# A change to a kernel

A Trainium2 kernel in raw Bass. Each change is traced through the code before it is run; then its result is given, and at the end why.

## The inputs

From the reference program:

~~~python
D_MODEL = 1024
BATCH = 1
SEQ = 256
DEPTH = 2
CHUNK = 64
HEAD_DIM = 64
QBLOCK = 128
ROPE_THETA = 10000.0
EPS = 1e-6
NEG = -1e30
A_HEADS = 8
IDX_HEADS = 4
IDX_DIM = 64
IDX_TOPK_MAX = 256
B_HEADS = 8
B_PAST_CHUNKS = 8
B_REL_CLIP = 256
C_HEADS = 8
D_HEADS = 8
D_KV_HEADS = 2
D_GROUP = D_HEADS // D_KV_HEADS
D_WINDOW = 128
D_WINDOW_CHUNKS = -(-D_WINDOW // CHUNK)
D_FF = 2816
CONV_WIDTH = 3
N_EVEN = (DEPTH + 1) // 2
N_ODD = DEPTH // 2
EVEN_SPLITS = (A_HEADS * HEAD_DIM, A_HEADS * HEAD_DIM, A_HEADS * HEAD_DIM,
               IDX_HEADS * IDX_DIM, IDX_DIM, IDX_HEADS,
               B_HEADS * HEAD_DIM, B_HEADS * HEAD_DIM, B_HEADS * HEAD_DIM)
ODD_SPLITS = (C_HEADS * HEAD_DIM, C_HEADS * HEAD_DIM, C_HEADS * HEAD_DIM, C_HEADS,
              D_HEADS * HEAD_DIM, D_KV_HEADS * HEAD_DIM, D_KV_HEADS * HEAD_DIM)
EVEN_IN = sum(EVEN_SPLITS)
ODD_IN = sum(ODD_SPLITS)
EVEN_OUT = (A_HEADS + B_HEADS) * HEAD_DIM
DEPTH_2 = 1
CONV_CH = D_MODEL
CONV_K = 31
def setup_inputs(seed=0):
    out = dict(first_inputs(seed))
    for name, value in second_inputs(seed + 1).items():
        if name != "x":
            out[name + "_2"] = value
    return out
def setup_inputs(seed=0):
    import zlib
    import numpy as np
    out = dict(_drawn_inputs(seed))
    spreads = {}
    factors = {'sinks': 8.0,
     'conv_dw_b_2': 8.0,
     'conv_ln_g_2': 3.172,
     'conv_ln_b_2': 26.839,
     'delta_norm_g_2': 3.784,
     'g_pl_2': 23.722,
     'g_pl_proj_2': 9.739,
     'g_ffn_2': 2.715}
    for name, (base, spread) in spreads.items():
        noise = np.random.default_rng([zlib.crc32(name.encode()), seed]).standard_normal(out[name].shape)
        drawn = base * np.exp(spread * noise) if base else spread * noise
        out[name] = jnp.asarray(drawn.astype(out[name].dtype))
    for name, factor in factors.items():
        out[name] = (out[name] * factor).astype(out[name].dtype)
    return out
~~~

## The kernel

This version passes the check below. Parts that the changes do not touch are left out, as marked.

~~~python
from contextlib import ExitStack
import numpy as np
import concourse.bass as bass
from concourse import mybir
ALU = mybir.AluOpType
ACT = mybir.ActivationFunctionType
AX = mybir.AxisListType
F32 = mybir.dt.float32
F32R = mybir.dt.float32r
P = 128
TOK = 256
TT = TOK // P
D = 1024
KT = D // P
# ... lines 15 to 37 left out
    for key, a, n in EVEN_BLOCKS:
# ... lines 39 to 50 left out
        for key, weight, a, b in round_:
# ... lines 52 to 62 left out
def rounds():
# ... lines 64 to 70 left out
    for r in range(HEADS):
        slots = [(("qk", r), "w_in_2", 2048 + r * P, 3072 + r * P)]
# ... lines 73 to 76 left out
OUT_SLOT = (2, 3, 0, 1)
# ... lines 78 to 96 left out
def evens_first(a):
    return np.concatenate([a[..., 0::2], a[..., 1::2]], -1)
def pack_stream(inputs):
    plan = stream_plan()
    out = np.zeros((len(plan), P, SLOT), np.float32)
# ... lines 102 to 124 left out
class Packer:
    def __init__(self):
        self.at, self.parts, self.n = {}, [], 0
    def add(self, name, a):
        a = np.ascontiguousarray(a, np.float32).reshape(P, -1)
        self.at[name] = (self.n, a.shape[1])
        self.n += a.shape[1]
        self.parts.append(a)
    def packed(self):
        return np.concatenate(self.parts, 1), self.at
def constants_1():
    c = Packer()
    p = np.arange(P)[:, None]
    s = np.arange(TOK)[None, :]
    causal, window = [], []
    for t in range(TT):
        w = P * (t + 1)
        q = t * P + p
        causal.append(np.where(s[:, :w] <= q, 0.0, MASKED))
        near = q // 64 - s[:, :w] // 64
        window.append(np.where((near >= 0) & (near <= 2), 0.0, MASKED))
    c.add("causal", np.concatenate(causal, 1))
    c.add("window", np.concatenate(window, 1))
    c.add("upto", np.stack([(t * P + p <= s) for t in range(TT)], 1))
    half = np.arange(0, HD, 2, dtype=np.float32)
    inv = (np.float32(1.0) / (np.float32(10000.0) ** (half / np.float32(HD)))).astype(np.float32)
    ang = (np.arange(TOK, dtype=np.float32)[:, None] * inv[None]).astype(np.float32).astype(np.float64)
    cos, sin = np.cos(ang), np.sin(ang)
    tiled = lambda a: a.reshape(TT, P, HD).transpose(1, 0, 2)
    c.add("cos", tiled(np.concatenate([cos, cos], 1)))
    c.add("sin", tiled(np.concatenate([-sin, sin], 1)))
# ... lines 156 to 163 stand in the diff
    c.add("off", np.where(both(k <= m, k >= m) > 0, 0.0, -1e30))
    for b in [1] + LEVELS:
        joined = (k // (2 * b) == m // (2 * b)) & (k // b != m // b)
        above, below = joined & (k < m), joined & (k > m)
        c.add(f"one_minus_join{b}", (k == m)[:, None, :] - (both(above, below) if b == 1 else both(below, above)))
    c.add("mean", np.full((P, 1), 1.0 / D))
# ... lines 170 to 188 left out
def pack_gains(inputs):
    return np.stack([inputs[n] if i is None else inputs[n][i] for n, i in GAINS])
def pack_rows(inputs):
    return np.concatenate([inputs[n][i].reshape(-1) for n, i, _ in ROWS])[None]
def param_places():
    shapes = {"ffn_conv_w": (2, 3, 2 * FF), "ffn_conv_b": (2, 2 * FF), "qkv_conv_w_2": (1, 5, 3 * D), "conv_dw_w_2": (1, 31, D),
              "conv_dw_b_2": (1, D), "conv_ln_g_2": (1, D), "conv_ln_b_2": (1, D), "delta_norm_g_2": (1, P)}
    empty = {name: np.zeros(shape, np.float32) for name, shape in shapes.items()}
# ... lines 197 to 201 left out
    def one(self, key=0):
        self.values[key] = len(self.values) + 1
        return self.sem, 1
    def at(self, key=0):
        return self.sem, self.counted[key] if self.counted else 1
EVENTS = {
# ... lines 208 to 217 left out
    "norm_high": "the same rounded into xhi",
    "norm_low": "the same's remainders in xlo",
# ... lines 220 to 252 left out
    "gated": "silu of the gate channels",
# ... lines 254 to 256 left out
    "early_copied": "a pair of channel tiles summed token-major copied, (layer, j)",
# ... lines 258 to 262 left out
    "beta_tanh": "tanh of half of beta's input",
# ... lines 264 to 270 left out
    "tanh_made": "tanh for a silu or sigmoid, by name",
    "conv_gated": "silu, doubled",
    "qk_turned": "q and k token-major in bank 2, h",
# ... lines 274 to 278 left out
    "v_turned": "v of heads 2i and 2i + 1 token-major in bank 2",
# ... lines 280 to 312 left out
    "o_final": "outputs normalized and gated in xn, (h, t)",
    "glu_cleared": "zeros around glu's channels",
    "tanh_used": "the doubled product with the sigmoid is written",
    "slot_read_act": "tanh of both gates is written",
# ... lines 317 to 325 left out
    "conv_tanh": "tanh of half, q",
    "conv_silu": "silu, doubled, q",
    "conv_high": "the same rounded into xhi",
    "conv_low": "the same's remainders in xlo",
    "conv_out_read": "product with the gate, of conv_out or delta_out, key of the slot",
    "mix_made": "sum of the two, q",
    "mix_high": "the same rounded into xhi",
    "mix_low": "the same's remainders in xlo",
# ... lines 334 to 341 left out
    "gate_tanh_made": "tanh of half of the gate's input, unit; the output's second half, (final, t)",
# ... lines 343 to 381 left out
                  ("proj", 3, 1): (2, 0), ("proj", 3, 2): (2, 1), ("proj", 5, 1): (4, 0), ("proj", 5, 2): (4, 1),
                  ("proj", 6, 1): (5, 0), ("proj", 6, 2): (5, 1)},
         "odd": {("proj", b + 1, 1 + t): (b, t) for b in range(4) for t in range(TT)}}
# ... lines 385 to 391 stand in the diff
END_SPINS = (5, 8)
TURN_ORDER = {layer: list(turns.values()) for layer, turns in TURNS.items()}
INDEX_AT = {("proj", 2, 1): (0, 1), ("proj", 2, 2): (2, 3), ("proj", 2, 3): (4, 5), ("proj", 3, 0): (6, 7)}
# ... lines 395 to 400 left out
MIX_SLOTS = [("ab", -1, 0)] + [(slot[0], r, 2 * i) for r, slots in enumerate(ROUNDS) for i, slot in enumerate(slots)] \
# ... lines 402 to 405 left out
CONVS = [key for key, _, _ in MIX_SLOTS if key[0] in ("qk", "v")]
ORDINAL_OF_CONV = {key: n for n, key in enumerate(CONVS)}
# ... lines 408 to 413 left out
def tanh_order():
    order = []
    for r in range(len(ROUNDS)):
        for i in range(TICKS):
# ... lines 418 to 420 left out
            if r < HEADS and i == 3:
                order.append(("conv", ("qk", r)))
            if r < HEADS and r % 2 == 0 and i == 5:
                order.append(("conv", ("v", r // 2)))
# ... lines 425 to 427 left out
TANH_OF, TANH_BEFORE, LAST_TANH = tanh_order()
# ... lines 429 to 440 left out
def build(nc, dram, counted, stop=None):
# ... lines 442 to 448 left out
    with ctx:
        S = {name: Event(ctx.enter_context(nc.semaphore(name)), counted.get(name)) for name in EVENTS}
# ... lines 451 to 458 left out
        def sb(name, shape, dt=F32, where=ctx):
            return where.enter_context(nc.sbuf_tensor(name, shape, dt))
# ... lines 461 to 465 left out
        halves = sb("halves", [P, 2, KT * TOK + 64], F32R)
        xhi, xlo = [halves[:, m, 0:KT * TOK].rearrange("p (k c) -> p k c", k=KT) for m in range(2)]
        zhi, zlo = [halves[:, m, 48:48 + KT * TOK].rearrange("p (k c) -> p k c", k=KT) for m in range(2)]
        gain = sb("gain", [P, D])
        ident = sb("ident", [P, P])[:, :]
# ... lines 471 to 519 left out
            forget_row = sb("forget_row", [P, TOK], F32R, area)
        first.close()
        with ExitStack() as area:
# ... lines 523 to 528 stand in the diff
            o_lo = sb("o_lo", [P, KT, TOK], F32R, area)
            twice_b = sb("twice_b", [P, KT], F32, area)
            half_g = sb("half_g", [P, KT], F32, area)
# ... lines 532 to 538 left out
            tanh = sb("tanh", [P, 2, 512], F32, area)
# ... lines 540 to 561 left out
            glu_in = sb("glu_in", [P, 3, TOK + 30], F32, area)
            gts = sb("gts", [P, 2, KT, TOK], F32, area)
            cst2 = sb("cst2", [P, dram["consts2"].shape[1]], F32, area)
            par2 = sb("par2", [P, dram["params2"].shape[1]], F32, area)
            sum_row = sb("sum_row", [P, 4 * P], F32R, area)
            conv_sum = sb("conv_sum", [P, TOK], F32, area)
            gain_5 = gts[:, 1, 0:4, :].rearrange("p k c -> p (k c)")
        with ExitStack() as area:
            sb("space1", [P, 24], F32, area)
            hhi2 = sb("hhi2", [P, FT, TOK], F32R, area)
            hlo2 = sb("hlo2", [P, FT, TOK], F32R, area)
            sg2 = sb("sg2", [P, 2, TOK], F32, area)
# ... lines 574 to 627 left out
        def qk_of(kind, h, t):
            w = P * (t + 1)
            rows_ = slice(base(h), base(h) + HD)
# ... lines 631 to 651 left out
        def tile_logits(t):
            return slice(0, P) if t == 0 else slice(P, 3 * P)
# ... lines 654 to 657 left out
        def gate_columns(unit):
            b, _, c = unit
            return slice(b * 512, (b + 1) * 512) if c is None else slice(b * 512 + c * TOK, b * 512 + (c + 1) * TOK)
# ... lines 661 to 667 left out
        def operand(k):
            if k == "o":
                return o_hi, o_lo
            return (zhi, zlo) if k in (0, 2, 7, "mix") else (xhi, xlo)
        def summed(n, t):
            return S["weights_used"].at(n) if t else S["first_summed"].at(n)
        def slot_read(key):
            if key[0] in ("qk", "v"):
                return S["taps5"].at((key, 1))
            if key[0] == "gates":
                return S["slot_read_act"].at(key)
# ... lines 679 to 684 stand in the diff
            return S["conv_gated"].at(name[1]) if name[0] == "conv" else S["tanh_used"].at(name)
        def channel_tile(key, m):
            return m * HEADS + key[1] if key[0] == "qk" else 2 * HEADS + 2 * key[1] + m
# ... lines 688 to 690 left out
        SHARED_SLOTS = [slot_of[key] for key in [("up0", 1), ("up1", 1), ("qk", 0), ("up2", 1)]
# ... lines 692 to 695 left out
        def _(sp):
            sp.dma_start(gain[0:1, :], dram["gains"][0:1, :]).then_inc(gain_0_loaded, 16)
            for t in range(TT):
                sp.dma_start(x[:, t, 0:D], dram["x"][t * P:(t + 1) * P, :]).then_inc(x_loaded[t], 16)
                if t == 0:
                    sp.dma_start(ident, dram["ident"]).then_inc(ident_loaded, 16)
# ... lines 702 to 705 left out
            for t in range(TT):
                for half in range(2):
                    c = slice(half * 512, (half + 1) * 512)
# ... lines 709 to 712 left out
        def _(pool):
# ... lines 714 to 733 left out
            def deviation_5(t):
                c = slice(t, t + 1)
# ... lines 736 to 742 left out
            def split_shared(key):
                n = slot_of[key]
                pool.wait_ge(*S["weights_high"].at((n, 1)))
                c = slice(0, SLOT // 2)
                pool.tensor_tensor(wlo[:, n % RING, c], raw[:, n % RAW, c], whi[:, n % RING, c].bitcast(F32),
                                   ALU.subtract).then_inc(*S["pool_weights_low"].one((n, 0)))
# ... lines 749 to 788 left out
            for t in range(TT):
                deviation(4, t)
                deviation_5(t)
                if t == 0:
                    split_shared(("qk", 0))
# ... lines 794 to 796 left out
            def prepare(h, i):
                if h >= HEADS:
                    return
                if i == 4:
                    pool.wait_ge(*S["qk_squared"].at((h, 3)))
                    for m in range(2):
                        by = 4.0 * (P if m == 0 else 1)
                        c = slice(m * TT, (m + 1) * TT)
# ... lines 805 to 817 left out
            def split_half(n, half):
                if n in POOL_SLOTS:
                    pool.wait_ge(*S["weights_high"].at((n, half)))
                    c = slice(half * SLOT // 2, (half + 1) * SLOT // 2)
                    pool.tensor_tensor(wlo[:, n % RING, c], raw[:, n % RAW, c], whi[:, n % RING, c].bitcast(F32),
                                       ALU.subtract).then_inc(*S["pool_weights_low"].one((n, half)))
# ... lines 824 to 868 left out
        def _(pe):
# ... lines 870 to 872 left out
            def tokens_in_order(ap):
                return ap.rearrange("p (t b c) -> p t c b", t=TT, b=2)
# ... lines 875 to 902 left out
            def wait_split(k, t, halves=(0, 1)):
                for half in halves:
                    pe.wait_ge(*S["norm_low"].at((k, t, half)))
            def gate_products(unit):
# ... lines 907 to 910 left out
                for half in range(2):
# ... lines 912 to 918 left out
                    for k in range(4):
                        kt = 4 * half + k
# ... lines 921 to 927 left out
            def project(layer, blocks, b, i, norm):
# ... lines 929 to 939 left out
                for k in range(4):
                    if n < 2 and t == 0 and k % 2 == 0:
                        pe.wait_ge(*S["weights_low"].at((n, k // 2)))
                    kt = 4 * half + k
# ... lines 944 to 959 left out
            def index_scores(units):
# ... lines 961 to 964 left out
                for u in units:
                    h, t = index_unit(u)
                    r = slice(base(h), base(h) + HD)
# ... lines 968 to 986 left out
            def attend(layer, s):
                e = head_at(layer, s - 2)
                if e is not None:
# ... lines 990 to 995 left out
                    for j in range(3):
                        last = nc.tensor.transpose(ps[:, 6, j * P:(j + 1) * P], prob[:, e % 3, j * P:(j + 1) * P], ident)
# ... lines 998 to 1016 left out
                for at in (s, s + 1):
                    old, o = bank_before(layer, at)
                    if old == "head":
# ... lines 1020 to 1031 left out
            def out_part(layer, blocks, g, sub):
# ... lines 1033 to 1047 left out
                c = slice(half * 512, (half + 1) * 512)
                for k in range(2):
                    kt = 2 * OUT_SLOT[g] + k
                    last = three(ps[:, sub, :], mhi[:, kt, t * P:(t + 1) * P], mlo[:, kt, t * P:(t + 1) * P],
# ... lines 1052 to 1056 left out
            def down(key, tiles, a_hi, a_lo, ready):
                slots = tiles // 2
                def tile(i, t):
# ... lines 1060 to 1066 left out
                    for half in range(2):
                        c = slice(half * 512, (half + 1) * 512)
                        for k in range(2):
                            kt = 2 * i + k
                            last = three(ps[:, 4 + 2 * t + half, :], a_hi[:, kt, t * P:(t + 1) * P],
                                         a_lo[:, kt, t * P:(t + 1) * P], in_order(wh[:, k, c]), in_order(wl[:, k, c]),
                                         kt == 0, kt == tiles - 1)
# ... lines 1074 to 1083 left out
            def half_slot(key, m, part):
# ... lines 1085 to 1095 left out
                hi, lo = (o_hi, o_lo) if key[0] == "delta_out" else (xhi, xlo)
                for kt in range(part * KT // 2, (part + 1) * KT // 2):
                    if key == ("conv_out", 0) and m == 0 and kt % 2 == 0:
                        pe.wait_ge(*S["conv_low"].at(kt // 2))
                    if key[0] == "z":
                        width = wh.shape[2]
                        last = three(ps[:, o % 2, m * width:(m + 1) * width], xhi[:, kt, m * P:(m + 1) * P],
                                     xlo[:, kt, m * P:(m + 1) * P], in_order(wh[:, kt, :]), in_order(wl[:, kt, :]),
# ... lines 1104 to 1110 stand in the diff
                n = slot_of["ab"]
                if t == 0:
                    wait_low(pe, n)
                wh, wl = used(whi, n), used(wlo, n)
                for kt in range(KT):
                    if kt % 4 == 0:
                        wait_split(5, t, (kt // 4,))
                    last = three(ps[:, 3, t * 32:(t + 1) * 32], xhi[:, kt, t * P:(t + 1) * P], xlo[:, kt, t * P:(t + 1) * P],
                                 wh[:, kt, :], wl[:, kt, :], kt == 0, kt == KT - 1)
# ... lines 1120 to 1136 left out
            def prepare(h, i):
                if h >= HEADS:
                    return
                if i == 3:
                    c = ORDINAL_OF_CONV[("qk", h)]
                    pe.wait_ge(*S["conv_gated"].at(("qk", h)))
                    if h:
                        pe.wait_ge(*S["qk_ratio_made"].at(h - 1))
# ... lines 1145 to 1151 stand in the diff
                    if h:
                        pe.wait_ge(*S["cross_made"].at(h - 1))
                    for m in range(2):
                        for t in range(TT):
                            last = nc.tensor.transpose(ps[:, 3, (2 * m + t) * P:(2 * m + t + 1) * P],
                                                       qk_tok[:, h % 2, m, t, :], ident)
                    last.then_inc(*S["qk_back"].one(h))
                    if h % 2 == 0:
                        c = ORDINAL_OF_CONV[("v", h // 2)]
                        pe.wait_ge(*S["conv_gated"].at(("v", h // 2)))
# ... lines 1162 to 1168 stand in the diff
                        pe.wait_ge(*S["v_made"].at(h // 2))
                    if h == 0:
                        pe.wait_ge(*S["rows_low"].at("mixer"))
# ... lines 1172 to 1187 left out
            def level_turn(h):
# ... lines 1189 to 1191 left out
                for y in range(4):
                    last = nc.tensor.transpose(ps[:, 4, y * P:(y + 1) * P], inv_t[:, h % 2, y, :].bitcast(F32), ident)
# ... lines 1194 to 1371 left out
            for li, (layer, blocks) in enumerate(LAYERS):
# ... lines 1373 to 1393 left out
                down(f"down{li}", FT, hhi, hlo, lambda kt: pe.wait_ge(*S["hidden_low"].at((li, kt))))
# ... lines 1395 to 1424 left out
            down("mix_out", KT, zhi, zlo, lambda kt: pe.wait_ge(*S["mix_low"].at(kt // 2)))
# ... lines 1426 to 1434 left out
            down("down2", FT, hhi2, hlo2, lambda kt: pe.wait_ge(*S["hidden_low"].at((2, kt))))
# ... lines 1436 to 1452 left out
        def _(act):
            split_to = [0]
            def split(last):
                while split_to[0] <= min(last, len(plan) - 1):
# ... lines 1457 to 1460 left out
                    act.activation(used(whi, n), used(raw, n), ACT.Copy).then_inc(*S["weights_high"].one((n, 1)))
                    split_to[0] += 1
            def split_half(n, half):
# ... lines 1464 to 1467 left out
                act.activation(whi[:, n % RING, c], raw[:, n % RAW, c], ACT.Copy).then_inc(*S["weights_high"].one((n, half)))
# ... lines 1469 to 1517 left out
            def split_first(n, half):
                if half == 0:
                    act.wait_ge(weights_loaded[n], 16)
                k = slice(2 * half, 2 * half + 2)
                act.activation(used(whi, n)[:, k, :], used(raw, n)[:, k, :], ACT.Copy)\
                    .then_inc(*S["weights_high"].one((n, half)))
                split_to[0] = n + 1
            def round_turned(k, parts=((0, 0), (0, 1), (1, 0), (1, 1))):
                for t, half in parts:
                    act.wait_ge(*S["norm_turned"].at((k, t, half)))
                    act.activation(operand(k)[0][:, 4 * half:4 * half + 4, t * P:(t + 1) * P],
                                   ps[:, 4 + 2 * t + half, :].rearrange("p (i c) -> p i c", i=4), ACT.Copy,
                                   scale=par_at("delta_norm_g_2", 0) if k == "o" else 1.0)\
                        .then_inc(*S["norm_high"].one((k, t, half)))
            def copy_block(layer, blocks, b, t):
# ... lines 1533 to 1540 left out
                act.activation(dst, ps[:, proj_bank(b, t), :], ACT.Copy).then_inc(*S["copied"].one((layer, b, t)))
            def copy_turned(layer, blocks, b, t):
# ... lines 1543 to 1546 left out
                act.activation(dst[:, 0:tiles, t * P:(t + 1) * P],
                               ps[:, 3, 0:tiles * P].rearrange("p (i c) -> p i c", i=tiles), ACT.Copy)\
# ... lines 1549 to 1562 left out
            def forget_high():
                act.wait_ge(*S["rows_summed"].at("odd"))
                act.wait_ge(*S["rows_cleared"].at("odd"))
                act.activation(forget_row[0:8, :], ps[0:8, 6, 0:TOK], ACT.Copy).then_inc(*S["rows_high"].one("odd"))
            def attend(layer, s):
                e = head_at(layer, s - 2)
                if e is not None:
# ... lines 1570 to 1572 left out
                    act.activation(probT[:, e % 4, :], ps[:, 6, 0:3 * P], ACT.Copy).then_inc(*S["probs_copied"].one((layer, e)))
                p = pair_at(layer, s - 3)
                if p is not None:
                    act.wait_ge(*S["values_done"].at((layer, p)))
                    act.activation(mhi[:, mixed_tile(p), :], ps[:, 7, p % 2 * TOK:(p % 2 + 1) * TOK], ACT.Copy)\
# ... lines 1578 to 1589 left out
            def copy_early(li):
                for j in range(EARLY):
# ... lines 1592 to 1594 left out
                    act.activation(xn[:, 0, j * 512:(j + 1) * 512], ps[:, j, :], ACT.Copy).then_inc(*S["early_copied"].one((li, j)))
            def up(li):
                copy_early(li)
                act.wait_ge(params_loaded, 16)
                for j in range(FT + 2):
# ... lines 1600 to 1610 left out
                    if 1 <= j < FT + 1:
                        i = j - 1
                        act.wait_ge(*S["taps_done"].at((li, i, 0)))
                        act.activation(sg[:, i % 2, :], cv[:, i % 2, 0, :], ACT.Silu).then_inc(*S["gated"].one((li, i)))
                    if j >= 2:
                        i = j - 2
                        act.wait_ge(*S["hidden"].at((li, i)))
                        act.activation(hhi[:, i, :], hf[:, i % 2, :], ACT.Copy).then_inc(*S["hidden_high"].one((li, i)))
            def up2():
                copy_early(2)
                for j in range(FT + 1):
                    if j < FT:
# ... lines 1623 to 1627 left out
                        act.activation(sg2[:, j % 2, :], ps[:, up_bank(j), 0:TOK], ACT.Silu).then_inc(*S["gated"].one((2, j)))
                    if j >= 1:
                        i = j - 1
                        act.wait_ge(*S["hidden"].at((2, i)))
                        act.activation(hhi2[:, i, :], hf2[:, i % 2, :], ACT.Copy).then_inc(*S["hidden_high"].one((2, i)))
                act.wait_ge(*S["p_turned"].at())
                act.activation(phi[:, :, :], ps[:, up_bank(FT - 2), :].rearrange("p (k c) -> p k c", k=2), ACT.Copy)\
                    .then_inc(*S["p_high"].one())
            def evacuate(key):
                o, n = ORDINAL[key], slot_of[key]
                act.wait_ge(*S["weights_used"].at(n))
                src = ps[:, o % 2, :]
                if key[0] in ("qk", "v"):
# ... lines 1641 to 1648 stand in the diff
                elif key[0] in ("glu", "z"):
                    if TANH_BEFORE[key]:
                        act.wait_ge(*tanh_free(TANH_BEFORE[key]))
                    if key[0] == "glu":
                        act.activation(tanh[:, TANH_OF[key], 0:TOK], src[:, TOK:2 * TOK], ACT.Tanh, scale=0.5)\
                            .then_inc(*S["tanh_made"].one(key))
                    else:
                        act.activation(tanh[:, TANH_OF[key], :], src, ACT.Tanh, scale=0.5).then_inc(*S["tanh_made"].one(key))
# ... lines 1657 to 1659 left out
            def conv_tanh(key):
                c = ORDINAL_OF_CONV[key]
                act.wait_ge(*S["taps5"].at((key, 1)))
                name = ("conv", key)
                if TANH_BEFORE[name]:
                    act.wait_ge(*tanh_free(TANH_BEFORE[name]))
                act.activation(tanh[:, TANH_OF[name], :].rearrange("p (m c) -> p m c", m=2), conv[:, c % 2, :, :], ACT.Tanh,
                               scale=0.5).then_inc(*S["tanh_made"].one(name))
            def prepare(h, i):
                if h >= HEADS:
                    return
                if i == 3:
                    act.wait_ge(*S["qk_turned"].at(h))
# ... lines 1673 to 1679 left out
                if i == 4:
                    act.wait_ge(*S["qk_rstd_ready"].at(h))
                    for y in range(4):
                        act.activation(qk_tok[:, h % 2, y // 2, y % 2, :], ps[:, 2, y * P:(y + 1) * P], ACT.Copy,
                                       scale=qk_rstd[:, y:y + 1]).then_inc(*S["qk_scaled"].one((h, y)))
                if i == 5:
# ... lines 1686 to 1688 left out
                    act.activation(qk_feat[:, :, :], ps[:, 3, :].rearrange("p (m c) -> p m c", m=2), ACT.Copy)\
                        .then_inc(*S["qk_feat_made"].one(h))
                    if h % 2 == 0:
                        act.wait_ge(*S["v_turned"].at(h // 2))
                        if h >= 4:
                            act.wait_ge(*S["rest_made"].at(h - 3))
                        act.activation(v_tok[:, h % 4:h % 4 + 2, :, :],
                                       ps[:, 2, :].rearrange("p (m t c) -> p m t c", m=2, t=2), ACT.Copy, scale=0.5)\
# ... lines 1697 to 1708 left out
            def sum_rows_high():
                act.wait_ge(*S["rows_summed"].at("mixer"))
                act.wait_ge(*S["rows_cleared"].at("mixer"))
                act.activation(sum_row[0:8, :], ps[0:8, 6, :], ACT.Copy).then_inc(*S["rows_high"].one("mixer"))
            def level_copies(h, i):
                if i == 0:
                    act.wait_ge(*S["joined"].at((h, i, 5)))
                    act.activation(turned, ps[:, 5, :].rearrange("p (y c) -> p y c", y=4), ACT.Copy)\
                        .then_inc(*S["inverse_t"].one((h, 1)))
                elif i < len(LEVELS) - 1:
                    for b in (4, 5):
                        act.wait_ge(*S["joined"].at((h, i, b)))
                        last = act.activation(inv_t[:, h % 2:3:2 - h % 2, 2 * b - 8:2 * b - 6, :],
                                              ps[:, b, :].rearrange("p (y s c) -> p s y c", y=2, s=2), ACT.Copy)
                    last.then_inc(*S["inverse_t"].one((h, i + 1)))
                else:
                    if i == len(LEVELS):
                        act.wait_ge(*S["joined"].at((h, i, 4)))
                        act.activation(inv[:, :, :], ps[:, 4, :].rearrange("p (y c) -> p y c", y=4), ACT.Copy)\
                            .then_inc(*S["inverse_done"].one(h))
                    act.wait_ge(*S["joined"].at((h, i, 5)))
                    act.activation(inv_t[:, h % 2, :, :], ps[:, 5, :].rearrange("p (y c) -> p y c", y=4), ACT.Copy)\
                        .then_inc(*S["inverse_t"].one((h, i + 1)))
            def level(h, i):
                if not 0 <= h < HEADS:
                    return
                if i == 0:
                    act.wait_ge(*S["triangle_made"].at(h))
                    act.activation(turned, upper[:, h % 2, :, :], ACT.Copy).then_inc(*S["upper_rounded"].one(h))
                if i in COPIES_FIRST:
                    level_copies(h, COPIES_FIRST[i])
            def level_late(h, i):
                if not 0 <= h < HEADS:
                    return
                if i == 0:
                    act.wait_ge(*S["inverse_turned"].at(h))
                    act.activation(inv[:, :, :], ps[:, 4, :].rearrange("p (y c) -> p y c", y=4), ACT.Copy)\
# ... lines 1746 to 1748 left out
            def chain(h, i):
                if not 0 <= h < HEADS:
                    return
                if i == 0:
# ... lines 1753 to 1755 left out
                    for r in range(2):
                        act.activation(values[:, first_tile(r), :], ps[:, 6, r * P:(r + 1) * P], ACT.Copy,
                                       scale=beta[:, r, r * 8 + h:r * 8 + h + 1]).then_inc(*S["first_values"].one((h, r)))
                if i == 1:
                    act.wait_ge(*S["second_solved"].at(h))
                    for r in range(2):
                        t = 1 - r
                        act.activation(values[:, second_tile(r), :], ps[:, 6, t * P:(t + 1) * P], ACT.Copy,
# ... lines 1764 to 1774 left out
            def conv_norm(i):
                if i == 1:
                    for q in range(4):
# ... lines 1778 to 1780 left out
                        act.activation(squares(q), cacc[:, 2 * q:2 * q + 2, :], ACT.Square).then_inc(*S["conv_squared"].one(q))
# ... lines 1782 to 1784 left out
                if 3 <= i < 7:
# ... lines 1786 to 1789 left out
                    for m in range(2):
                        j = 2 * q + m
                        act.activation(cacc[:, j, :], cacc[:, j, :], ACT.Identity, scale=half_g[:, j:j + 1],
                                       bias=par_at("conv_ln_b_2", j)).then_inc(*S["conv_affine"].one(j))
                    act.wait_ge(*S["conv_affine"].at(2 * q + 1))
                    act.activation(tanh[:, q % 2, :].rearrange("p (m c) -> p m c", m=2), cacc[:, 2 * q:2 * q + 2, :],
                                   ACT.Tanh, scale=0.5).then_inc(*S["conv_tanh"].one(q))
            def round_conv(q):
# ... lines 1798 to 1804 stand in the diff
                act.activation(neg_rate[:, :], row_at["a_log_2"], ACT.Exp).then_inc(*S["act_step"].one(1))
                act.wait_ge(*S["act_step"].at(0))
                act.activation(ab[:, 3, :, 0:16], ab[:, 2, :, 0:16], ACT.Ln, bias=1.0).then_inc(*S["ab_ln"].one())
# ... lines 1808 to 1836 left out
            for r in range(len(ROUNDS)):
                for i in range(TICKS):
# ... lines 1839 to 1845 left out
                    if r < HEADS and i == 3:
                        conv_tanh(("qk", r))
# ... lines 1848 to 1857 left out
                    if r == 9 and i in TURN_O_AT:
                        if i == min(TURN_O_AT):
                            act.wait_ge(*S["conv_low"].at(3))
# ... lines 1861 to 1863 left out
            for q in range(4):
# ... lines 1865 to 1867 left out
                act.activation(zhi[:, 2 * q:2 * q + 2, :], gts[:, 0, 2 * q:2 * q + 2, :], ACT.Copy).then_inc(*S["mix_high"].one(q))
# ... lines 1869 to 1872 left out
            for t in range(TT):
                act.activation(pl[:, t, :], ps[:, 2 * t:2 * t + 2, :].rearrange("p a b -> p (a b)"), ACT.Copy)\
# ... lines 1875 to 1885 left out
            def last_half(t):
                act.wait_ge(*S["rstd_ready"].at((8, t)))
                act.wait_ge(*S["gate_tanh_used"].at(("gain", t)))
                act.activation(xn[:, t, 512:D], xn[:, t, 512:D], ACT.Copy, scale=rstd[:, t:t + 1])\
# ... lines 1890 to 1903 left out
        def _(dve):
# ... lines 1905 to 1909 left out
            def split(last):
                while split_to[0] <= min(last, len(plan) - 1):
                    n = split_to[0]
                    if n in SHARED_SLOTS:
                        dve.wait_ge(*S["weights_high"].at((n, 1)))
                        c = slice(SLOT // 2, SLOT)
                        dve.tensor_tensor(wlo[:, n % RING, c], raw[:, n % RAW, c], whi[:, n % RING, c].bitcast(F32),
                                          ALU.subtract).then_inc(*S["weights_low"].one((n, 1)))
                    elif n not in POOL_SLOTS:
                        dve.wait_ge(*S["weights_high"].at((n, 1)))
                        dve.tensor_tensor(used(wlo, n), used(raw, n), used(whi, n).bitcast(F32), ALU.subtract)\
                            .then_inc(*S["weights_low"].one((n, 1)))
                    split_to[0] += 1
            def split_half(n, half):
                if n not in POOL_SLOTS:
                    dve.wait_ge(*S["weights_high"].at((n, half)))
                    c = slice(half * SLOT // 2, (half + 1) * SLOT // 2)
                    dve.tensor_tensor(wlo[:, n % RING, c], raw[:, n % RAW, c], whi[:, n % RING, c].bitcast(F32),
                                      ALU.subtract).then_inc(*S["weights_low"].one((n, half)))
                split_to[0] = n + 1
            def normalize_first(t, half):
                dve.wait_ge(*S["norm_turned"].at((0, "gain", half)))
                dve.wait_ge(*S["rstd_ready"].at((0, t)))
                c = slice(half * 512, (half + 1) * 512)
# ... lines 1934 to 1990 left out
            def split_first(n, half):
                k = slice(2 * half, 2 * half + 2)
                dve.wait_ge(*S["weights_high"].at((n, half)))
                dve.tensor_tensor(used(wlo, n)[:, k, :], used(raw, n)[:, k, :], used(whi, n)[:, k, :].bitcast(F32),
                                  ALU.subtract).then_inc(*S["weights_low"].one((n, half)))
# ... lines 1996 to 2128 left out
            def attend(layer, s):
# ... lines 2130 to 2149 left out
                if p is not None:
                    dve.wait_ge(*S["mixed_high"].at((layer, p)))
                    dve.tensor_tensor(mlo[:, mixed_tile(p), :], ps[:, 7, p % 2 * TOK:(p % 2 + 1) * TOK],
                                      mhi[:, mixed_tile(p), :].bitcast(F32), ALU.subtract).then_inc(*S["mixed_low"].one((layer, p)))
            def up(li):
                for j in range(FT + 2):
# ... lines 2156 to 2167 left out
                    if 1 <= j < FT + 1:
                        i = j - 1
                        dve.wait_ge(*S["gated"].at((li, i)))
# ... lines 2171 to 2175 left out
                    if j >= 2:
                        i = j - 2
                        dve.wait_ge(*S["hidden_high"].at((li, i)))
                        dve.tensor_tensor(hlo[:, i, :], hf[:, i % 2, :], hhi[:, i, :].bitcast(F32), ALU.subtract)\
                            .then_inc(*S["hidden_low"].one((li, i)))
            def up2():
                for j in range(FT + 1):
                    if j < FT:
                        split(slot_of[("up2", j)] + AHEAD)
                        dve.wait_ge(*S["gated"].at((2, j)))
# ... lines 2186 to 2189 left out
                    if j >= 1:
                        i = j - 1
                        dve.wait_ge(*S["hidden_high"].at((2, i)))
                        dve.tensor_tensor(hlo2[:, i, :], hf2[:, i % 2, :], hhi2[:, i, :].bitcast(F32), ALU.subtract)\
                            .then_inc(*S["hidden_low"].one((2, i)))
                dve.wait_ge(*S["p_high"].at())
                dve.tensor_tensor(plo[:, :, :], ps[:, up_bank(FT - 2), :].rearrange("p (k c) -> p k c", k=2),
                                  phi[:, :, :].bitcast(F32), ALU.subtract).then_inc(*S["p_low"].one())
# ... lines 2198 to 2224 left out
            def sum_rows_low():
                dve.wait_ge(*S["rows_high"].at("mixer"))
                dve.tensor_tensor(sum_row[32:40, :], ps[0:8, 6, :], sum_row[0:8, :].bitcast(F32), ALU.subtract)\
                    .then_inc(*S["rows_low"].one("mixer"))
            def evacuate(key, part):
                if part and key[0] not in ("qk", "v"):
# ... lines 2231 to 2233 left out
                if key[0] in ("qk", "v"):
                    c = ORDINAL_OF_CONV[key]
                    for k in ((0, 1), (3, 4))[part]:
                        d = k - 2
                        for m in range(2):
# ... lines 2239 to 2242 left out
                            to, of = (slice(-d, TOK), slice(0, TOK + d)) if d < 0 else (slice(0, TOK - d), slice(d, TOK))
                            ins = dve.scalar_tensor_tensor(conv[:, c % 2, m, to], src[:, m * TOK:(m + 1) * TOK][:, of],
                                                           par_at("taps5", k * 3 * HEADS + channel_tile(key, m)),
                                                           conv[:, c % 2, m, to], ALU.mult, ALU.add)
                            ins.then_inc(*(S["taps5"].one((key, m)) if k == 4 else S["tap5"].one((key, k, m))))
                elif key[0] == "glu":
# ... lines 2249 to 2254 left out
                    dve.scalar_tensor_tensor(glu_in[:, j % 3, 15:15 + TOK], tanh[:, TANH_OF[key], 0:TOK], 1.0, src[:, 0:TOK],
                                             ALU.add, ALU.mult).then_inc(*S["tanh_used"].one(key))
                elif key[0] == "z":
                    dve.wait_ge(*S["tanh_made"].at(key))
                    c = slice(key[1] * TOK, (key[1] + 1) * TOK)
                    dve.scalar_tensor_tensor(xn[:, :, c], tanh[:, TANH_OF[key], :].rearrange("p (t c) -> p t c", t=2), 1.0,
# ... lines 2261 to 2276 left out
                    f = gts[:, 0, 2 * q:2 * q + 2, :]
                    dve.tensor_tensor(f, f, g, ALU.add).then_inc(*S["mix_made"].one(q))
            def conv_gate(key):
# ... lines 2280 to 2287 stand in the diff
                    src = glu_in[:, j % 3, k:k + TOK]
                    sums = ps[:, 7, (k % 2) * TOK:(k % 2 + 1) * TOK]
                    w = par_at("taps31", k * KT + j)
# ... lines 2291 to 2304 left out
                    if k == 30:
                        dve.wait_ge(*S["taps31"].at((j, k)))
                        dve.tensor_tensor(cacc[:, j, :], sums, odd_taps[:, :], ALU.add).then_inc(*S["taps31"].one((j, 31)))
# ... lines 2308 to 2340 left out
            def level_first(h, i):
# ... lines 2342 to 2345 left out
                if i == 7:
                    dve.wait_ge(*S["check_product"].at(h))
                    dve.scalar_tensor_tensor(prod[:, 1, :, :], ps[:, 4, :].rearrange("p (y c) -> p y c", y=4), -1.0,
                                             ident.unsqueeze(1).broadcast_to([P, 4, P]), ALU.mult, ALU.add).then_inc(*S["residual"].one(h))
# ... lines 2350 to 2378 left out
            def conv_norm(i):
                if i == 0:
                    dve.wait_ge(*S["conv_mean"].at())
                    mean = ps[:, 2, 0:TOK].unsqueeze(1).broadcast_to([P, KT // 2, TOK])
                    for half in range(2):
                        at = cacc[:, half * KT // 2:(half + 1) * KT // 2, :]
                        dve.tensor_tensor(at, at, mean, ALU.subtract).then_inc(*S["conv_centered"].one(half))
                if i == 1:
# ... lines 2387 to 2391 left out
                    for t in range(TT):
                        last = dve.tensor_tensor_reduce(glu_in[:, t, 0:P], ps[:, 2, TOK + t * P:TOK + (t + 1) * P], ident,
                                                        0.25, 1e-5, ALU.mult, ALU.add, conv_rsd[:, t:t + 1])
                    last.then_inc(*S["conv_var"].one())
                if 4 <= i < 8:
                    q = i - 4
                    at = cacc[:, 2 * q:2 * q + 2, :]
                    dve.wait_ge(*S["conv_tanh"].at(q))
                    dve.scalar_tensor_tensor(at, tanh[:, q % 2, :].rearrange("p (m c) -> p m c", m=2), 1.0, at,
                                             ALU.add, ALU.mult).then_inc(*S["conv_silu"].one(q))
                if 3 <= i < 7:
# ... lines 2403 to 2405 left out
                    at = cacc[:, 2 * q:2 * q + 2, :]
# ... lines 2407 to 2411 left out
            def mix_lows(q):
                at = (slice(None), slice(2 * q, 2 * q + 2), slice(None))
                dve.wait_ge(*S["mix_high"].at(q))
                dve.tensor_tensor(zlo[at], gts[:, 0, 2 * q:2 * q + 2, :], zhi[at].bitcast(F32), ALU.subtract)\
# ... lines 2416 to 2423 stand in the diff
                    if layer == "even" and place == ("proj", 0, 3):
                        dve.wait_ge(consts_loaded, 16)
                        dve.wait_ge(rows_loaded, 16)
                        dve.wait_ge(ident_loaded, 16)
                        dve.tensor_tensor(pick_row[:, 0:8], ident[:, 0:8], ident[:, 32:40], ALU.add)\
# ... lines 2429 to 2469 left out
            for r in range(len(ROUNDS)):
                for i in range(TICKS):
# ... lines 2472 to 2482 left out
                    if r < HEADS and i == 3:
                        conv_gate(("qk", r))
# ... lines 2485 to 2552 left out
def pack_distances(inputs):
    q = np.arange(P)[:, None]
    distance = np.concatenate([t * P + q - np.arange(P * (t + 1))[None] for t in range(TT)], 1)
    return inputs["rel_bias"][0][:, distance + 256].transpose(1, 0, 2).reshape(P, -1)
def arrays(inputs):
    return {
        "x": inputs["x"][0], "p": inputs["p_2"][0, 0], "stream": pack_stream(inputs), "ident": np.eye(P, dtype=np.float32),
# ... lines 2560 to 2577 left out
~~~

## The check

Each version is built for the chip and then run in the instruction-level simulator with its race detector on. The run must end, and the outputs must be finite and agree with the reference within bounds. A version can fail by a data race, a semaphore race, a deadlock, NaN or inf, wrong values, a read of memory that it has not written, or a refusal by the build. The simulator fills memory that was never written with NaN and refuses most reads of bytes that still belong to an earlier tile.

## Change 1, to the kernel above

~~~diff
--- before.py
+++ after.py
@@ -156,8 +156,8 @@
     return c.packed()
 def constants_2():
     c = Packer()
-    k = np.arange(P)[:, None]
-    m = np.arange(P)[None, :]
+    token = np.concatenate([np.arange(0, P, 2), np.arange(1, P, 2)])
+    k, m = token[:, None], token[None, :]
     both = lambda forward, backward: np.stack([forward, backward], 1).astype(np.float32)
     c.add("cum", both(k <= m, k >= m))
     c.add("tail", both(k > m, k < m))
@@ -385,7 +385,7 @@
 SPINS = {0: (2, 3, 0), 1: (8, 2, 0), 2: (0, 0, 4), 3: (8, 2, 0), 5: (0, 0, 2), 6: (0, 4, 0), 7: (0, 0, 0)}
 SPIN_BANK = {1: 7, 3: 7}
 LEAD = RING
-TOKENS_EVENS_FIRST = (1, 3, 6)
+TOKENS_EVENS_FIRST = (1, 3, 5, 6)
 EARLY = 2
 SPIN_BANK[5] = 2
 AB_SPINS = (6, 2)
@@ -523,6 +523,7 @@
             with ExitStack() as convs:
                 cacc = sb("cacc", [P, KT, TOK], F32, convs)
                 conv = sb("conv", [P, 2, 2, TOK], F32, convs)
+                gated = sb("gated", [P, 2, TOK], F32, convs)
                 qk_tok = sb("qk_tok", [P, 2, 2, TT, P], F32, convs)
             sb("space3", [P, 8], F32, area)
             o_hi = sb("o_hi", [P, KT, TOK], F32R, area)
@@ -679,6 +680,10 @@
             if key[0] in ("glu", "z"):
                 return S["tanh_used"].at(key)
             return S["conv_out_read"].at(key)
+        def by_parity(ap):
+            return ap.rearrange("p (a c b) -> p a b c", b=2, c=P // 2)
+        def evens_first_of(ap):
+            return ap.rearrange("p (a b c) -> p a b c", b=2, c=P // 2)
         def squares(q):
             return conv[:, q % 2, :, :] if q >= 2 else tanh[:, q, :].rearrange("p (m c) -> p m c", m=2)
         def tanh_free(name):
@@ -1104,7 +1109,7 @@
                                      kt == 0, kt == KT - 1)
                     else:
                         last = three(ps[:, o % 2, m * TOK:(m + 1) * TOK], wh[:, kt, :], wl[:, kt, :],
-                                     hi[:, kt, :], lo[:, kt, :], kt == 0, kt == KT - 1)
+                                     tokens_in_order(hi[:, kt, :]), tokens_in_order(lo[:, kt, :]), kt == 0, kt == KT - 1)
                 if m == 1 and part == 1:
                     last.then_inc(*S["weights_used"].one(n))
             def ab_products(t):
@@ -1145,7 +1150,7 @@
                     for m in range(2):
                         for t in range(TT):
                             last = nc.tensor.transpose(ps[:, 2, (2 * m + t) * P:(2 * m + t + 1) * P],
-                                                       conv[:, c % 2, m, t * P:(t + 1) * P], ident)
+                                                       gated[:, m, t * P:(t + 1) * P], ident)
                     last.then_inc(*S["qk_turned"].one(h))
                 if i == 5:
                     pe.wait_ge(*S["qk_scaled"].at((h, 3)))
@@ -1162,7 +1167,7 @@
                         for m in range(2):
                             for t in range(TT):
                                 last = nc.tensor.transpose(ps[:, 2, (2 * m + t) * P:(2 * m + t + 1) * P],
-                                                           conv[:, c % 2, m, t * P:(t + 1) * P], ident)
+                                                           gated[:, m, t * P:(t + 1) * P], ident)
                         last.then_inc(*S["v_turned"].one(h // 2))
                 if i == 6:
                     if h % 2 == 0:
@@ -1641,8 +1646,7 @@
                     c = ORDINAL_OF_CONV[key]
                     for m in range(2):
                         if c >= 2:
-                            old = CONVS[c - 2]
-                            act.wait_ge(*(S["qk_turned"] if old[0] == "qk" else S["v_turned"]).at(old[1]))
+                            act.wait_ge(*S["conv_gated"].at(CONVS[c - 2]))
                         act.activation(conv[:, c % 2, m, :], src[:, m * TOK:(m + 1) * TOK], ACT.Copy,
                                        scale=par_at("taps5", 2 * 3 * HEADS + channel_tile(key, m)))\
                             .then_inc(*S["conv_begun"].one((key, m)))
@@ -1798,7 +1802,9 @@
                 act.wait_ge(*S["conv_silu"].at(q))
                 if q == 0:
                     act.wait_ge(*S["weights_used"].at(slot_of[("gates", KT - 1)]))
-                act.activation(xhi[:, 2 * q:2 * q + 2, :], cacc[:, 2 * q:2 * q + 2, :], ACT.Copy).then_inc(*S["conv_high"].one(q))
+                at = slice(2 * q * TOK, (2 * q + 2) * TOK)
+                act.activation(evens_first_of(halves[:, 0, at]), by_parity(cacc.rearrange("p k c -> p (k c)")[:, at]), ACT.Copy)\
+                    .then_inc(*S["conv_high"].one(q))
             def decay_logs():
                 act.wait_ge(*S["ab_abs"].at())
                 act.activation(ab[:, 2, :, 0:16], ab[:, 1, :, 0:16], ACT.Exp, scale=-1.0).then_inc(*S["act_step"].one(0))
@@ -2280,8 +2286,12 @@
                 c = ORDINAL_OF_CONV[key]
                 name = ("conv", key)
                 dve.wait_ge(*S["tanh_made"].at(name))
-                dve.scalar_tensor_tensor(conv[:, c % 2, :, :], tanh[:, TANH_OF[name], :].rearrange("p (m c) -> p m c", m=2), 1.0,
-                                         conv[:, c % 2, :, :], ALU.add, ALU.mult).then_inc(*S["conv_gated"].one(key))
+                if c:
+                    old = CONVS[c - 1]
+                    dve.wait_ge(*(S["qk_turned"] if old[0] == "qk" else S["v_turned"]).at(old[1]))
+                dve.scalar_tensor_tensor(evens_first_of(gated.rearrange("p m c -> p (m c)")), by_parity(tanh[:, TANH_OF[name], :]), 1.0,
+                                         by_parity(conv[:, c % 2, :, :].rearrange("p m c -> p (m c)")), ALU.add, ALU.mult)\
+                    .then_inc(*S["conv_gated"].one(key))
             def long_taps(tick, part):
                 taps = TAPS.get(tick, [])
                 for j, k in taps[part * len(taps) // 2:(part + 1) * len(taps) // 2]:
@@ -2416,8 +2426,9 @@
                     .then_inc(*S["mix_low"].one(q))
             def low_conv(q):
                 dve.wait_ge(*S["conv_high"].at(q))
-                at = (slice(None), slice(2 * q, 2 * q + 2), slice(None))
-                dve.tensor_tensor(xlo[at], cacc[at], xhi[at].bitcast(F32), ALU.subtract).then_inc(*S["conv_low"].one(q))
+                at = slice(2 * q * TOK, (2 * q + 2) * TOK)
+                dve.tensor_tensor(evens_first_of(halves[:, 1, at]), by_parity(cacc.rearrange("p k c -> p (k c)")[:, at]),
+                                  evens_first_of(halves[:, 0, at]).bitcast(F32), ALU.subtract).then_inc(*S["conv_low"].one(q))
             first_norm()
             for li, (layer, blocks) in enumerate(LAYERS):
                 for at, place in enumerate(POSITIONS[layer]):
~~~

### Trace

1. Hunks in order.
- `constants_2`: `k, m` become `token[:, None]`, `token[None, :]`, in the order 0,2,..,126,1,..,127. This reaches cum, tail, off and the joins.
- `TOKENS_EVENS_FIRST` gains norm 5, whose operand is `xhi, xlo`.
- `gated` [P, 2, TOK] F32 enters `convs`, between `conv` and `qk_tok`.
- Helpers `by_parity` and `evens_first_of`.
- PE `half_slot`: moving operands go through `tokens_in_order`.
- PE qk and v transposes into bank 2 read `gated`.
- ACT `evacuate`: the wait for reuse of `conv` becomes `conv_gated` of `CONVS[c - 2]`.
- ACT `round_conv` and DVE `low_conv`: `xhi`/`xlo` are written permuted.
- DVE `conv_gate`: writes `gated`, and waits for the previous turn.

2. Are the two helper orders consistent? `by_parity` reads token 128a + 2c + b, with c up to 63. `evens_first_of` writes it at 128a + 64b + c. For a=0: token 0 to 0, token 2 to 1, token 1 to 64, token 127 to 127. `tokens_in_order` ("p (t b c) -> p t c b") walks t, c, b and so reads 0, 64, 1, 65, which is natural order. The two are inverses.

3. Does every consumer of norm 5 agree? qk, v, glu and gates get natural order in `ps[:, o % 2, ...]`, so the taps stay natural. z and ab use `xhi[:, kt, m * P:(m + 1) * P]` or the `t` form as stationary, so their token-major rows come out evens first. q, k and v are transposed from `gated`, also evens first. Masks compare token numbers, so cum, off and tail match these rows. For b=1, tokens 0 and 1 sit at positions 0 and 64, and `k // 2 == m // 2` finds them there. The printed masks act on full 128 by 128 blocks, where a row and column permutation carries through. The norm's own permutation and parts of the chain are left out; nothing printed contradicts the order.

4. Do the outputs return to natural order? The delta output is in `xn`, evens first, and is turned into `o_hi`/`o_lo`. `delta_out` reads them through `tokens_in_order`. `conv_out` reads `xhi`, which `round_conv` now fills evens first from natural `cacc`. Both products are natural, as are the gates, so the mix and `zhi` stay natural.

5. `round_conv` for q=0 covers columns 0..511 of `halves[:, 0]`, that is k=0,1. For q=3 it covers 1536..2047. `xhi` and `xlo` each start at column 0 of their own 2112-column half, so the ranges are the same as before. The operands have three free dimensions (4, 2, 64). `low_conv` subtracts the same positions. The q=0 wait on the last gates slot still stands before the overwrite.

6. Is reuse of `gated` guarded? c=0 has no predecessor. c=1 waits for `qk_turned` or `v_turned` of `CONVS[0]`, and so on up to the last. PE waits on `conv_gated` before each transpose, so write, read and overwrite are ordered. Could the new waits form a cycle? The turn of c-1 needs only its own `conv_gated` and earlier head events; no need of c's gating appears in the printed lines. The order of v against qk within a round is partly left out.

7. Reuse of `conv`: its last reader is now the DVE product of `CONVS[c - 2]`, whose completion is `conv_gated`. The ACT wait covers that. The tanh reader finished earlier, since `conv_gate` waited on `tanh_made`.

8. Operand rules: `scalar_tensor_tensor` reads two SBUF inputs starting at partition 0 and writes SBUF, with F32 and step 2 on the inner dimension. Two SBUF inputs in one quadrant avoid the hang described by the Trainium skill's VectorE page. `gated` has 512 columns, so a,b,c = 4,2,64 fits.

9. Where does `gated` live? `with ExitStack() as convs:` closes right after `qk_tok`, and `space3`, `o_hi`, `o_lo`, `twice_b`, `half_g` are then allocated in `area`. The freed bytes are handed out again: `cacc` is meant to lie under `o_hi`, which explains `act.wait_ge(*S["conv_low"].at(3))` before the turns of o in round 9.
Offsets per partition, from the start of the area:
- Before: `cacc` 0..8192, `conv` 8192..12288, `qk_tok` 12288..16384.
- Reused: `space3` 0..32, `o_hi` 32..8224, `o_lo` 8224..16416, `twice_b` 16416..16448, `half_g` 16448..16480.
The old group ended at 16384, below 16416. Only `o_hi` and `o_lo` overlaid it.

10. After: `gated` takes 12288..14336 and `qk_tok` moves to 14336..18432. `space3` and everything after it are unchanged, so `twice_b` is still at 16416..16448 and `half_g` at 16448..16480. Both lie inside `qk_tok`. Its second head slot (h % 2 = 1) starts at 14336 + 2048 = 16384, so `qk_tok[:, 1, 0, 0, 8:16]` is `twice_b` and columns 16..23 are `half_g`. The tensors of lines 532 to 538 start at 16480 and at least the first of them is in the same range.

11. Is that overlap harmless by time? ACT writes `qk_tok[:, h % 2, y // 2, y % 2, :]` at i=4 for heads 1, 3, 5, 7, and PE reads it at i=5. `half_g` is read in `conv_norm` at i 3..6 as `scale=half_g[:, j:j + 1]`, after the heads' preparation. The writers of `half_g` and `twice_b` are left out. If they are made at the parameters' load, head 1 destroys them. If made late, they need an order after the PE transposes of head 7. `twice_b`, by its name, serves the long taps that run beside the heads. Nothing in the diff adds an order between these small tensors and `qk_tok`.

12. `o_lo` now covers the end of `conv`, all of `gated` and the first part of `qk_tok`. Their last readers are head 7's turns and the squares, before round 9. That overlay closes; the one in step 10 does not.

13. Weighing: the permutation arithmetic and the new waits hold. The layout shift of 2048 bytes puts live constants and neighbouring small tensors under `qk_tok`, written by ACT while DVE or others use them unordered. Overwritten coefficients would also give wrong numbers, but the race detector should meet the unordered accesses first. The remaining doubt is in the unprinted allocations and their writers. The forecast is a data race.

Verdict before the run: it fails with a data race (chance of passing: 15 in 100).

### Result

The version was refused by the build.

~~~text
AssertionError: scalar_tensor_tensor: in0 lowers to [[1024, 128], [128, 4], [1, 2], [2, 64]], which has 3 free dimensions of more than one element; the compiler back end takes at most two besides the partition dimension (contiguous dimensions merge: slice or rearrange the operand so that they do, or issue one scalar_tensor_tensor per outer index) (the compiler back end: "ScalarTensorTensor instruction requires 2D or 3D inputs")
  line 2584, in make: return nc, build(nc, dram, counted)
  line 1909, in build: @block.vector
  line 2495, in _: conv_gate(("qk", r))
  line 2292, in conv_gate: dve.scalar_tensor_tensor(evens_first_of(gated.rearrange("p m c -> p (m c)")), by_parity(tanh[:, TANH_OF[name], :]), 1.0,
~~~

## Trying a fix

The build refuses the `scalar_tensor_tensor` of `conv_gate`. Step 8 counted its free dimensions as 4, 2, 64 and accepted them. The message gives `in0`, which is the tanh operand, as [128, 4], [1, 2], [2, 64] after the partition pair: three free dimensions, where this instruction takes two. The change's `by_parity` caused it. One instruction per outer index a leaves 2 and 64, and the printed error offers that form. The limit names this instruction; `low_conv` uses `tensor_tensor`, so it stays. The space fault of steps 9 and 10 would likely show next: 8192 + 4096 + 2048 + 4096 = 18432 passes `twice_b` at 16416. So `gated` must go without shifting other tensors: ACT writes tanh evens first, DVE multiplies in place there, PE turns from there, and `tanh_free` waits for the turn.

~~~diff
--- before.py
+++ after.py
@@ -524,5 +524,4 @@
                 cacc = sb("cacc", [P, KT, TOK], F32, convs)
                 conv = sb("conv", [P, 2, 2, TOK], F32, convs)
-                gated = sb("gated", [P, 2, TOK], F32, convs)
                 qk_tok = sb("qk_tok", [P, 2, 2, TT, P], F32, convs)
             sb("space3", [P, 8], F32, area)
@@ -688,5 +687,8 @@
             return conv[:, q % 2, :, :] if q >= 2 else tanh[:, q, :].rearrange("p (m c) -> p m c", m=2)
         def tanh_free(name):
-            return S["conv_gated"].at(name[1]) if name[0] == "conv" else S["tanh_used"].at(name)
+            if name[0] == "conv":
+                kind, at = name[1]
+                return (S["qk_turned"] if kind == "qk" else S["v_turned"]).at(at)
+            return S["tanh_used"].at(name)
         def channel_tile(key, m):
             return m * HEADS + key[1] if key[0] == "qk" else 2 * HEADS + 2 * key[1] + m
@@ -1151,5 +1153,6 @@
                         for t in range(TT):
                             last = nc.tensor.transpose(ps[:, 2, (2 * m + t) * P:(2 * m + t + 1) * P],
-                                                       gated[:, m, t * P:(t + 1) * P], ident)
+                                                       tanh[:, TANH_OF[("conv", ("qk", h))],
+                                                            (m * TT + t) * P:(m * TT + t + 1) * P], ident)
                     last.then_inc(*S["qk_turned"].one(h))
                 if i == 5:
@@ -1168,5 +1171,6 @@
                             for t in range(TT):
                                 last = nc.tensor.transpose(ps[:, 2, (2 * m + t) * P:(2 * m + t + 1) * P],
-                                                           gated[:, m, t * P:(t + 1) * P], ident)
+                                                           tanh[:, TANH_OF[("conv", ("v", h // 2))],
+                                                                (m * TT + t) * P:(m * TT + t + 1) * P], ident)
                         last.then_inc(*S["v_turned"].one(h // 2))
                 if i == 6:
@@ -1668,5 +1672,6 @@
                 if TANH_BEFORE[name]:
                     act.wait_ge(*tanh_free(TANH_BEFORE[name]))
-                act.activation(tanh[:, TANH_OF[name], :].rearrange("p (m c) -> p m c", m=2), conv[:, c % 2, :, :], ACT.Tanh,
+                act.activation(evens_first_of(tanh[:, TANH_OF[name], :]),
+                               by_parity(conv[:, c % 2, :, :].rearrange("p m c -> p (m c)")), ACT.Tanh,
                                scale=0.5).then_inc(*S["tanh_made"].one(name))
             def prepare(h, i):
@@ -2287,10 +2292,10 @@
                 name = ("conv", key)
                 dve.wait_ge(*S["tanh_made"].at(name))
-                if c:
-                    old = CONVS[c - 1]
-                    dve.wait_ge(*(S["qk_turned"] if old[0] == "qk" else S["v_turned"]).at(old[1]))
-                dve.scalar_tensor_tensor(evens_first_of(gated.rearrange("p m c -> p (m c)")), by_parity(tanh[:, TANH_OF[name], :]), 1.0,
-                                         by_parity(conv[:, c % 2, :, :].rearrange("p m c -> p (m c)")), ALU.add, ALU.mult)\
-                    .then_inc(*S["conv_gated"].one(key))
+                turned_tanh = evens_first_of(tanh[:, TANH_OF[name], :])
+                source = by_parity(conv[:, c % 2, :, :].rearrange("p m c -> p (m c)"))
+                for a in range(2 * TT):
+                    last = dve.scalar_tensor_tensor(turned_tanh[:, a, :, :], turned_tanh[:, a, :, :], 1.0,
+                                                    source[:, a, :, :], ALU.add, ALU.mult)
+                last.then_inc(*S["conv_gated"].one(key))
             def long_taps(tick, part):
                 taps = TAPS.get(tick, [])
~~~

Each of the four products has at most two free dimensions and covers its own 128 columns, and the last one signals for all. Removing `gated` restores the old addresses, so the overlap goes too. New risks are a cycle, since a tanh slot that holds a conv product now stays taken until PE has turned it, a left-out reader of tanh that waits for another event, and a refusal of the three-dimensional `tensor_tensor` in `low_conv`. A pass is more likely than not. Chance of passing: 70 in 100.

The patched version passed the check.

The run confirms that the four products build and that the longer hold on a tanh slot closes no cycle; the patched version was not run on a chip. The fault is cured. It gives up `gated`, and ACT refills a tanh slot that held a conv product only after PE has turned it. "So `gated` must go" is not shown: allocated after `conv_sum`, it would shift no other tensor of the area, though the left-out allocations do not show whether there is room for it. No run tested the space overlap alone.

## Why change 1 failed

The deciding rule comes from the message, and it holds for this instruction: neighbouring dimensions of nonzero step merge where the outer step equals inner step times inner count, and at most two of more than one element may remain besides the partition. In the `by_parity` views 128 is not 1 × 2 and 1 is not 2 × 64, so nothing merges. The output view does merge into one run. Before the change tanh and `conv` were read contiguously, which kept the call within the limit.

On a chip. The build refuses this version, so no program exists and nothing reaches a chip.

The trace in hindsight. Step 8 went wrong. It noted "step 2 on the inner dimension" and closed with "a,b,c = 4,2,64 fits". That proves the element count, not that the compiler back end takes the pattern for this instruction. Step 5 is imprecise: only the `by_parity(cacc...)` operand needs three free dimensions, because the evens-first views merge to one. `round_conv` and `low_conv` keep that view in the patched version, so the limit does not refuse their `activation` and `tensor_tensor`.

Steps 9 and 10 recount correctly from the printed allocations. Whether that overlap would have raced is not shown, since the refusal comes while the program is being built. In the patched version `qk_tok` again ends at 16384. Two remarks are loose by step 9's own offsets: `space3` at 0..32 also lies over `cacc`, so "Only `o_hi` and `o_lo` overlaid it" leaves it out, and `o_lo` from 8224 covers all of `conv` (8192..12288) but its first 32 bytes, not only its end as step 12 says. Step 13 ranked the possible race first, although a refusal by the build precedes any race.

To carry over. When a change feeds `scalar_tensor_tensor` a reordered view, write each operand as step and count pairs, merge those of nonzero step whose outer step equals inner step times inner count, leave out those of one element, and check that at most two free dimensions remain. Do so per instruction, since `activation` and `tensor_tensor` took the same view here.
